# A change to a kernel

A Trainium2 kernel in raw Bass. Each change is traced through the code before it is run; then its result is given, and at the end why.

## The inputs

From the reference program:

~~~python
D_MODEL = 1024
BATCH = 1
SEQ = 512
DEPTH = 2
N_MEM = 256
RMS_EPS = 1e-6
N_SUBNORMS = 6
ML_HEADS = 4
ML_QK_DIM = D_MODEL // 2 // ML_HEADS
ML_V_DIM = D_MODEL // ML_HEADS
ML_CHUNK = 64
ML_GATE_CAP = 15.0
ML_IN_WIDTH = 2 * ML_HEADS * ML_QK_DIM + 2 * D_MODEL + 2 * ML_HEADS
SB_HEADS = 16
SB_HEAD_DIM = D_MODEL // SB_HEADS
SB_BLOCK = 128
XA_HEADS = 4
XA_HEAD_DIM = D_MODEL // XA_HEADS
D_FF = -(-8 * D_MODEL // (3 * 256)) * 256
N_ML_LAYERS = (DEPTH + 1) // 2
N_SB_LAYERS = DEPTH // 2
DEPTH_2 = 1
N_META = 16
HGRN_HEAD_V = 128
HGRN_WIDTH = D_MODEL // 2
HGRN_HEADS = HGRN_WIDTH // HGRN_HEAD_V
HGRN_EXPAND = 128
HGRN_KDIM = HGRN_HEADS * HGRN_EXPAND
CHUNK = 64
POOL_WINDOWS = (2, 4, 8, 16)
POOL_GROUPS = len(POOL_WINDOWS)
POOL_WIDTH = D_MODEL // 2
POOL_GROUP_DIM = POOL_WIDTH // POOL_GROUPS
D_FF_2 = 2816
CONV_WIDTH = 3
EPS = 1e-6
LOG_FLOOR = 1e-30
SPLITS = (HGRN_KDIM, HGRN_KDIM, HGRN_WIDTH, HGRN_WIDTH, POOL_WIDTH, D_MODEL, D_MODEL)
def setup_inputs(seed=0):
    out = dict(first_inputs(seed))
    for name, value in second_inputs(seed + 1).items():
        if name != "x":
            out[name + "_2"] = value
    return out
def setup_inputs(seed=0):
    import zlib
    import numpy as np
    out = dict(_drawn_inputs(seed))
    spreads = {}
    factors = {'ml_head_gain': 2.762,
     'meta_tokens_2': 2.862,
     'mix_norm_post_2': 3.044,
     'hgrn_out_norm_2': 5.481,
     'pool_scale_2': 4.024,
     'ffn_norm_post_2': 3.34,
     'ffn_conv_b_2': 8.0}
    for name, (base, spread) in spreads.items():
        noise = np.random.default_rng([zlib.crc32(name.encode()), seed]).standard_normal(out[name].shape)
        drawn = base * np.exp(spread * noise) if base else spread * noise
        out[name] = __import__('jax').numpy.asarray(drawn.astype(out[name].dtype))
    for name, factor in factors.items():
        out[name] = (out[name] * factor).astype(out[name].dtype)
    return out
~~~

## The kernel

This version passes the check below. Parts that the changes do not touch are left out, as marked.

~~~python
from contextlib import ExitStack
import numpy as np
import concourse.bass as bass
from concourse import mybir
from concourse.alu_op_type import AluOpType as ALU
F32 = mybir.dt.float32
F32R = mybir.dt.float32r
I32 = mybir.dt.int32
ACT = mybir.ActivationFunctionType
AX = mybir.AxisListType
P = 128
D = 1024
DT = D // P
S = 512
META = 16
N = S + META
# ... lines 17 to 23 left out
SB_H, SB_D = 16, 64
XA_H, XA_D = 4, 256
# ... lines 26 to 29 left out
RING = 4
# ... lines 31 to 50 left out
class Signal:
    def __init__(self, sem):
        self.sem, self.n = sem, 0
    def up(self, by=1):
        self.n += by
        return self.sem, by
    def now(self):
        return self.sem, self.n
    def at(self, n):
        return self.sem, n
# ... lines 61 to 63 left out
        self.at = -(-nc.sbuf_base // 64) * 64
    def place(self, name, shape, dt=F32, over=None):
        size = 4 * int(np.prod(shape[1:]))
        at = self.at if over is None else over
# ... lines 68 to 71 left out
CONST = {}
_at = 0
for _n, _w in (("ident", P), ("ones", P), ("neg_ones", P), ("neg_suffix", P), ("causal", P), ("strict", P),
               ("neg_fill", P), ("sel", ML_H * P), ("reset", N),
# ... lines 76 to 81 left out
def shape_constants():
# ... lines 83 to 85 left out
    put("ident", s == t)
    put("ones", 1.0)
    put("neg_ones", -1.0)
    put("neg_suffix", np.where(s >= t, -1.0, 0.0))
    put("causal", t >= s)
    put("strict", t > s)
    put("neg_fill", np.where(t > s, 0.0, -1e30))
# ... lines 93 to 96 left out
    for n, b in enumerate(LEVELS):
# ... lines 98 to 103 left out
ONE = [(META, N)]
TWO = [(0, HALF), (HALF, N)]
WIDE = [(0, S)]
MEM_PART = [(0, MEM)]
XS = slice(META, N)
G0 = META - 4
GW = N - G0
# ... lines 111 to 116 stand in the diff
    assert units.shape[0] == UNITS
    ctx = ExitStack()
    with ctx:
        pe, act, dve, pool, sp = nc.tensor, nc.scalar, nc.vector, nc.gpsimd, nc.sync
        m = Map(nc)
        sb = m.place
        sem = lambda name: Signal(ctx.enter_context(nc.semaphore(name)))
        x = sb("x", [P, DT, N])
        y_wide = m.at
        u_hi = sb("u_hi", [P, DT, N], F32R)
        u_lo = sb("u_lo", [P, DT, N], F32R)
# ... lines 128 to 151 left out
        ps = ctx.enter_context(nc.psum_tensor("ps", [P, 8, 512], F32))
        def area(at, *shape):
            size = int(np.prod(shape))
            assert at + size <= ARENA
            v = arena[:, at:at + size]
            if len(shape) == 2:
                return v.rearrange("p (a b) -> p a b", b=shape[1])
            if len(shape) == 3:
                return v.rearrange("p (a b c) -> p a b c", b=shape[1], c=shape[2])
            return v
        def halves(name, at, *shape):
            assert at + int(np.prod(shape)) <= ARENA
            v = sb(name, [P, *shape], F32R, over=arena_at + 4 * at)
            return v[(slice(None),) * (1 + len(shape))]
        tmp = area(tmp_at, 4, N)
        const = lambda name: consts[:, slice(*CONST[name])]
        ident, ones = const("ident"), const("ones")
# ... lines 169 to 174 left out
        ones_row = lambda n: const("ones")[0:n, 0:1].broadcast_to([n, S])
        flat = ps[:, :, :].rearrange("p b n -> p (b n)")
        ml_qT, ml_kT, ml_og = area(0, 4, S), area(2048, 4, S), area(8192, 8, S)
        ml_v = area(12288, 4, D)
        M_bc, floor_bc = area(16384, 4, S), area(18432, 4, S)
        gw, gb = area(20480, DT, 36), area(20480 + DT * 36, 4)
        sel_all = area(20480 + DT * 36 + 4, ML_H * P)
        gw_hi, gw_lo = (halves(f"gw{n}", 21504 + n * DT * 36, DT, 36) for n in range(2))
# ... lines 183 to 185 left out
        ml_w = area(4096, 2, SPAN)
        ml_h = area(22528, 4, S)
        den = [acc[:, 0:S], rstd_y[:, 0:S]]
        y_mix = area(0, 8, S)
        mem_in = area(4096, DT, MEM)
        m_hi, m_lo = halves("m_hi", 6144, DT, MEM), halves("m_lo", 8192, DT, MEM)
        rstd_m, m_sum, m_sq = tmp[:, 3, 0:MEM], tmp[:, 2, 0:MEM], tmp[:, 0:2, 0:MEM]
        xa_kT, xa_v, xa_qT = area(10240, DT, MEM), area(12288, 2, D), area(14336, 8, S)
        Pn, pT = area(3072, 8, MEM), area(5120, 4, S)
# ... lines 195 to 206 stand in the diff
        f, vp, q_hg, iT, g_hg = (proj[:, 4 * n:4 * n + 4, :] for n in range(5))
        flat_hn = lambda n: area(n * HN, HN)
        kT_hg, aT_hg, low_f = area(5 * HN, 4, N), area(6 * HN, 4, N), area(6 * HN, HN)
        work = 7 * HN
        masks = area(work, len(LEVELS), P).bitcast(I32)
        reset, inv = area(work + 896, N), area(work + 896 + N, 4, META)
        pool_w_sb = area(work + 1488, 4, P)
        bufs, _a = {}, work + 2000
        for name, size in (("e0", 1024), ("e1", 1024), ("a0", 1024), ("a1", 1024), ("sc", 1024), ("state", 512),
                           ("i_tok", 512), ("k_tok", 512), ("k_s", 1024)):
            bufs[name] = area(_a, size)
# ... lines 218 to 223 left out
        low = vecs[:, len(VEC) * DT + 4 * HALF_VEC["lower"]:len(VEC) * DT + 4 * HALF_VEC["lower"] + 4]
        sg = area(7 * HN, 16, N)
        y_mix2 = area(2 * DT * N, DT, N)
        landed = [sem(f"unit_landed{j}") for j in range(LAND)]
        unit_hi, unit_lo, unit_done = sem("unit_hi"), sem("unit_lo"), sem("unit_multiplied")
        x_loaded = [sem(f"x_loaded{n}") for n in range(DT // 2)]
        vecs_loaded, consts_loaded, gates_loaded, mem_loaded, mix_loaded, stored = (
            sem(n) for n in ("vecs_loaded", "consts_loaded", "gates_loaded", "mem_loaded", "mix_loaded", "out_stored"))
        full = [sem(f"bank{b}_full") for b in range(8)]
        emptied = [sem(f"bank{b}_emptied") for b in range(8)]
        act_own, dve_own, pool_own = sem("act_own"), sem("dve_own"), sem("pool_own")
        eps_set = sem("eps_set")
        x_new, u_hi_at, u_lo_at, x_sq, x_sum, rstd_at = (sem(n) for n in ("x_new", "u_hi", "u_lo", "x_squared", "x_summed", "rstd"))
        y_sum, rstd_y_at = sem("y_summed"), sem("rstd_y")
        mem_hi_at, mem_lo_at, mem_sq_at, mem_sum_at, rstd_m_at = (sem(n) for n in ("mem_hi", "mem_lo", "mem_squared", "mem_summed", "rstd_mem"))
        o_hi_at, o_lo_at = sem("mixed_hi"), sem("mixed_lo")
        ml_gate_v, ml_gate_s, ml_gw_hi, ml_gw_lo = (sem(n) for n in ("ml_gate_dve", "ml_gate_act", "ml_gw_hi", "ml_gw_lo"))
        ml_og_at, ml_arg, ml_exp, ml_s, ml_den, ml_h_at, ml_sq, ml_r, ml_gated, ml_scaled = (
# ... lines 242 to 249 stand in the diff
            sem(n) for n in ("hg_qk", "hg_i", "hg_k_copied", "hg_args", "hg_exp_k", "hg_exp_q", "hg_keys", "hg_queries", "hg_scores", "hg_i_tok",
                             "hg_k_tok", "hg_state", "hg_ends", "hg_o", "hg_o_squared", "hg_rstd", "hg_gated"))
        sg_at, z_at, b_hi_at, b_lo_at = (sem(n) for n in ("sg", "z", "branch_hi", "branch_lo"))
        holder = {}
        ready_at, emptied_at, emptied_by, banks_at = {}, {}, {}, {}
        def holds(name, banks, ready):
            s = emptied[banks[0]]
            s.n += 1
            ready_at[name], emptied_at[name], emptied_by[name], banks_at[name] = ready, (s.sem, s.n), (s.sem, 1), banks
            for b in banks:
                holder[b] = emptied_at[name]
        def u_rhs(k, c0, c1):
            return u_hi[:, k, c0:c1], u_lo[:, k, c0:c1]
# ... lines 263 to 268 left out
        def u_tok(k, b):
            cols = slice(META + b * P, META + (b + 1) * P)
            return u_hi[:, k, cols], u_lo[:, k, cols]
# ... lines 272 to 277 left out
        def tensor_engine():
# ... lines 279 to 283 left out
            def tile(u, q, k, rhs, parts, banks, first, last):
# ... lines 285 to 287 left out
                hi = w_hi[:, u % RING, q * P:(q + 1) * P]
                lo = w_lo[:, u % RING, q * P:(q + 1) * P]
                for h, (w, which) in enumerate(((hi, 0), (hi, 1), (lo, 0))):
# ... lines 291 to 358 left out
            def mlstm():
# ... lines 360 to 418 left out
                pe.wait_ge(*o_lo_at.at(8))
                outputs("ml_out", SQUARE, u_rhs, ONE, four)
            def attend_memory(l):
# ... lines 422 to 437 left out
                for i in range(2):
# ... lines 439 to 449 left out
                    for j in range(2):
                        h, B0 = 2 * i + j, 4 * j
                        pe.wait_ge(*xa_p.at(4 * l + h + 1))
                        for n in range(2):
                            await_empty([B0 + 2 + n])
                            for b in range(4):
                                ins = pe.transpose(ps[:, B0 + 2 + n, b * P:(b + 1) * P], Pn[:, 4 * j + b, n * P:(n + 1) * P], ident)
# ... lines 457 to 489 left out
            def stick_breaking():
                head(3, "sb_q", SQUARE, four, 3)
                outputs("sb_q", SQUARE, u_rhs, ONE, four, 3)
                outputs("sb_k", SQUARE, u_rhs, ONE, four)
                columns("sb", rstd[:, XS], 4, 7)
                by_token("sb_v", u_tok, 4)
                await_empty(range(8))
# ... lines 497 to 552 stand in the diff
                of_tile = lambda v, h, c: v[:, (h * nt + c) * T:(h * nt + c + 1) * T]
                levels = [B for B in LEVELS if B <= T]
                before = (0, 4, 11)[n_pass]
                if n_pass == 0:
                    await_empty(range(8))
                pe.wait_ge(*hg_qk.at(n_pass + 1))
                for c in range(nt):
# ... lines 560 to 577 left out
                for c in range(nt):
                    t = tiles_before + c
                    for bank, src, waits in ((4, o_hg, (hg_i.at(n_pass + 1), hg_it.at(t))), (5, ac[0], (hg_ke.at(2 * n_pass + 1), hg_kt.at(t)))):
                        for w_ in waits:
                            pe.wait_ge(*w_)
                        for h in range(HG_H):
                            ins = pe.transpose(ps[0:T, bank, h * P:(h + 1) * P], of_tile(src, h, c), ident)
# ... lines 585 to 605 left out
            def mix():
# ... lines 607 to 626 left out
                pe.wait_ge(*o_lo_at.at(24))
# ... lines 628 to 639 left out
        def scalar_engine():
            table = act.preload_act_table_set
            def hi_to(n):
                while unit_hi.n < min(n, UNITS):
# ... lines 644 to 647 left out
                    act.activation(w_hi[:, u % RING, :], w_land[:, u % LAND, :], ACT.Copy).then_inc(*unit_hi.up())
            def rsqrt_mean(name, parts, width, dst, raised):
                for b, (c0, c1) in enumerate(parts):
                    act.wait_ge(*ready_at[name, b])
                    act.activation(dst[:, c0:c1], ps[:, banks_at[name, b][0], 0:c1 - c0], ACT.Ln, bias=eps[:, 0:1],
                                   scale=1.0 / width).then_inc(*emptied_by[name, b])
# ... lines 654 to 656 left out
                act.activation(dst[:, a:z], dst[:, a:z], ACT.Exp, scale=-0.5).then_inc(*raised.up())
            def norm_step(n, k):
# ... lines 659 to 664 left out
                act.activation(u_hi[:, k, a:z], x[:, k, a:z], ACT.Copy, scale=col(gain, k)).then_inc(*u_hi_at.up())
# ... lines 666 to 690 left out
            def tokens(name, b, g, v_tok):
                act.wait_ge(*ready_at[name, g, b])
                act.activation(v_tok[:, b, g * 4 * P:(g + 1) * 4 * P], ps[:, 4 * g + b, :], ACT.Copy,
                               scale=rT[:, b:b + 1]).then_inc(*emptied_by[name, g, b])
            def mlstm():
# ... lines 696 to 749 left out
                for h in range(ML_H):
                    act.wait_ge(*ready_at["ml_bc", h, 1])
                    act.activation(floor_bc[:, h, :], ps[:, banks_at["ml_bc", h, 1][0], :], ACT.Copy).then_inc(*emptied_by["ml_bc", h, 1])
                for i in range(2):
                    for j in range(2):
                        h = 2 * i + j
                        act.wait_ge(*ml_arg.at(h + 1))
                        act.activation(ml_w[:, j, :], ml_w[:, j, :], ACT.Exp, scale=-1.0).then_inc(*ml_exp.up())
                    for j in range(2):
                        h, B0 = 2 * i + j, 3 * j
                        act.wait_ge(*ready_at["ml_den", h])
                        if i:
                            act.wait_ge(*o_lo_at.at(2 * h - 2))
                        act.activation(den[j], ps[:, B0, :], ACT.Abs).then_inc(*emptied_by["ml_den", h])
# ... lines 764 to 768 left out
                        act.activation(den[j], ps[:, 6 + j, :], ACT.Ln, bias=eps[:, 0:1], scale=1.0 / ML_DV).then_inc(*emptied_by["ml_ss", h])
                        act.wait_ge(*emptied_at["ml_ss", h])
                        act.activation(den[j], den[j], ACT.Exp, scale=-0.5).then_inc(*ml_r.up())
                    for n in range(4):
                        kk = 4 * i + n
                        act.wait_ge(*ml_scaled.at(kk + 1))
                        act.activation(u_hi[:, kk, XS], ml_h[:, n, :], ACT.Copy).then_inc(*o_hi_at.up())
                memory_load(0)
                y_out(0, "ml_out", SQUARE, y_mix, ONE, lambda o: memory_steps(0, o))
            def memory_load(l):
                act.wait_ge(*o_lo_at.at(8 * l + 8))
                act.dma_start(mem_in, memT.rearrange("(k p) n -> p k n", p=P)).then_inc(*mem_loaded.up(16))
            def memory_steps(l, o):
                if not 3 <= o < 7:
                    return
                for k in (2 * o - 6, 2 * o - 5):
                    if k == 0:
                        act.wait_ge(*mem_loaded.at(16 * (l + 1)))
                    act.activation(m_hi[:, k, :], mem_in[:, k, :], ACT.Copy, scale=col("mem", k)).then_inc(*mem_hi_at.up())
# ... lines 788 to 790 left out
            def attend_memory(l):
                n = 3 * l + 1
                scale = XA_D ** -0.5
# ... lines 794 to 812 left out
                for i in range(2):
                    for j in range(2):
# ... lines 815 to 818 left out
                        for b in range(4):
                            ins = act.activation(Pn[:, 4 * j + b, :], ps[:, B0 + b // 2, (b % 2) * MEM:(b % 2 + 1) * MEM], ACT.Exp,
                                                 bias=mx[:, 4 * j + b:4 * j + b + 1], scale=scale, accum_out=sm[:, 4 * j + b:4 * j + b + 1])
                        ins.then_inc(*emptied_by["xa_s", l, h])
                    for j in range(2):
# ... lines 824 to 827 left out
                        act.activation(pT[:, 2 * j + 1, :], ps[:, B0 + 3, :], ACT.Copy).then_inc(*emptied_by["xa_pT", l, h, 1])
                    for j in range(2):
                        h, B0 = 2 * i + j, 4 * j
                        for n_ in range(2):
                            act.wait_ge(*ready_at["xa_o", l, h, n_])
                            act.activation(u_hi[:, 2 * h + n_, XS], ps[:, B0 + n_, :], ACT.Copy).then_inc(*o_hi_at.up())
                y_out(3 * l + 1, f"xa_o{l}", SQUARE, y_mix, ONE)
                y_rstd(3 * l + 1, ONE)
            def ffn(i):
# ... lines 837 to 842 left out
                for o in range(2 * FT):
# ... lines 844 to 853 left out
                    else:
                        act.wait_ge(*hid_at.at(FT * i + f_ + 1))
                        act.activation(hid_hi[:, f_, :], tmp[:, 2 * (f_ % 2) + 1, 0:S], ACT.Copy).then_inc(*hid_hi_at.up())
                y_out(p, f"down{i}", DOWN, y_ffn, WIDE)
                y_rstd(p, ONE)
            def stick_breaking():
# ... lines 860 to 862 left out
                        hi_after(name, SQUARE, o)
                table("natural_log_exp_and_others")
                for j in range(8):
                    hi_to(UNIT["sb_v"] + j + LEAD + 1)
                    if j % 4 == 3:
                        if j == 3:
# ... lines 869 to 913 stand in the diff
                W, w = nt * T, HG_H * nt * T
                by_head = lambda v: v[:, 0:w].rearrange("p (h t) -> p h t", h=HG_H)
                levels = [B for B in LEVELS if B <= T]
                before, tiles_before = (0, 4, 11)[n_pass], (0, 1, 3)[n_pass]
                b_ = f[:, :, c0:c0 + W]
                if n_pass:
# ... lines 920 to 922 left out
                act.activation(by_head(o_hg), iT[:, :, c0:c0 + W], ACT.Copy).then_inc(*hg_i.up())
                for n, B in enumerate(levels):
                    e_, hb = ee[n % 2], B // 2
                    own = by_head(e_).rearrange("p h (n b) -> p h n b", b=B)
                    act.wait_ge(*hg_arg.at(before + n_pass + n + 1))
                    act.activation(own[:, :, :, 0:hb], own[:, :, :, 0:hb], ACT.Exp, scale=-1.0).then_inc(*hg_eA.up())
                    act.activation(own[:, :, :, hb:B], own[:, :, :, hb:B], ACT.Exp).then_inc(*hg_eB.up())
                last = b_.rearrange("p h (c t) -> p h c t", t=T)[:, :, :, T - 1:T]
                act.wait_ge(*hg_arg.at(before + n_pass + len(levels) + 1))
                act.activation(ee[0][:, 0:w], ee[0][:, 0:w], ACT.Exp).then_inc(*hg_eA.up())
                act.activation(decay_all[:, 0:HG_H * nt].rearrange("p (h c o) -> p h c o", h=HG_H, o=1), last, ACT.Exp)
                act.activation(by_head(ee[1]), b_, ACT.Exp).then_inc(*hg_eB.up())
                for c in range(nt):
                    t = tiles_before + c
                    for bank, dst, raised in ((4, i_tok, hg_it), (5, k_tok, hg_kt)):
# ... lines 938 to 940 left out
                        act.activation(dst[0:T, :], ps[0:T, bank, :], ACT.Copy).then_inc(*raised.up())
                act.wait_ge(*ready_at["hg_o", tiles_before + nt - 1])
                flat_o = o_hg[:, 0:w]
                if nt > 1:
                    act.activation(flat_o.rearrange("p (c m) -> p c m", c=nt), ps[:, 6:6 + nt, 0:HG_H * T], ACT.Copy).then_inc(*hg_o.up())
                else:
                    act.activation(flat_o, ps[:, 6, 0:w], ACT.Copy).then_inc(*hg_o.up())
                act.wait_ge(*hg_o.now())
                act.activation(ee[0][:, 0:w], flat_o, ACT.Square).then_inc(*hg_osq.up())
                for c in range(nt):
                    s0, s1 = c * HG_H * T, (c + 1) * HG_H * T
                    act.wait_ge(*ready_at["hg_ss", n_pass, c])
                    act.activation(ee[1][:, s0:s1], ps[:, 2 + c, 0:s1 - s0], ACT.Ln, bias=eps[:, 0:1], scale=1.0 / P).then_inc(*act_own.up())
                act.wait_ge(*act_own.now())
                act.activation(ee[1][:, 0:w], ee[1][:, 0:w], ACT.Exp, scale=-0.5).then_inc(*hg_r.up())
            def mix():
# ... lines 957 to 964 left out
                act.activation(gam, gam, ACT.Exp).then_inc(*mix_exp.up())
                hi_to(UNIT["mix_in"] + RING + 2)
                rsqrt_mean(("x", 6), TWO, D, rstd, rstd_at)
                for o in range(20):
                    hi_after("mix_in", PAIRS[:20], o)
                    if o == 4:
                        table("sigmoid_and_others")
                        act.wait_ge(*emptied_at["mix_in", 3])
                        act.activation(flat_hn(5), flat_hn(0), ACT.Sigmoid, scale=-1.0).then_inc(*mix_sig.up())
                        act.wait_ge(*mix_sig.now())
                        act.activation(flat_hn(0), flat_hn(0), ACT.Sigmoid).then_inc(*mix_sig.up())
                    if o == 8:
                        table("natural_log_exp_and_others")
                        act.wait_ge(*mix_clip.at(2))
                        act.activation(low_f, low_f, ACT.Ln).then_inc(*mix_log.up())
                        act.wait_ge(*mix_clip.at(3))
                        act.activation(flat_hn(0), flat_hn(0), ACT.Ln).then_inc(*mix_log.up())
# ... lines 982 to 993 left out
                for o in range(16):
# ... lines 995 to 997 left out
                    if o < 8:
                        act.activation(b_hi[:, o, :], aT_hg[:, o, :] if o < 4 else vp[:, o - 4, :], ACT.Copy).then_inc(*b_hi_at.up())
                for o in range(16):
                    hi_after("mix_branch", BRANCH, o)
                    if o % 2:
                        act.wait_ge(*z_at.at(o // 2 + 1))
                        act.activation(u_hi[:, o // 2, :], sq[:, 1, :], ACT.Copy).then_inc(*o_hi_at.up())
# ... lines 1005 to 1014 left out
        def vector_engine():
            def own():
                dve.wait_ge(*dve_own.now())
            def low_step(n, k):
# ... lines 1019 to 1021 left out
                dve.scalar_tensor_tensor(u_lo[:, k, a:z], x[:, k, a:z], col(gain, k), u_hi[:, k, a:z].bitcast(F32),
                                         ALU.mult, ALU.subtract).then_inc(*u_lo_at.up())
            def add(p, y, k, cols=XS):
                if k == 0:
                    dve.wait_ge(*rstd_y_at.at(p + 1))
                dve.scalar_tensor_tensor(y[:, k, :], y[:, k, :], col(POST[p], k), rstd_y[:, cols], ALU.mult, ALU.mult).then_inc(*dve_own.up())
                own()
                dve.tensor_tensor(x[:, k, cols], x[:, k, cols], y[:, k, :], ALU.add).then_inc(*x_new.up())
# ... lines 1030 to 1065 left out
            def mlstm():
# ... lines 1067 to 1126 left out
                for i in range(2):
# ... lines 1128 to 1169 left out
                    for n in range(4):
                        kk = 4 * i + n
                        dve.wait_ge(*o_hi_at.at(kk + 1))
                        dve.tensor_tensor(u_lo[:, kk, XS], ml_h[:, n, :], u_hi[:, kk, XS].bitcast(F32), ALU.subtract).then_inc(*o_lo_at.up())
                y_out(0, "ml_out", y_mix, META, S, lambda o: memory_steps(0, o))
            def memory_steps(l, o):
# ... lines 1176 to 1178 left out
                for k_ in [k - 1] * (k > 0) + [k] + [k + 1] * (k == DT - 2):
                    dve.wait_ge(*mem_hi_at.at(8 * l + k_ + 1))
                    dve.scalar_tensor_tensor(m_lo[:, k_, :], mem_in[:, k_, :], col("mem", k_), m_hi[:, k_, :].bitcast(F32),
                                             ALU.mult, ALU.subtract).then_inc(*mem_lo_at.up())
            def attend_memory(l):
                n, p = 3 * l + 1, 3 * l
                scale = XA_D ** -0.5
                def x_step(k):
# ... lines 1187 to 1191 left out
                    if k:
# ... lines 1193 to 1195 left out
                        dve.tensor_tensor(acc[:, XS], acc[:, XS], sq[:, k % 2, XS], ALU.add).then_inc(*x_sum.up())
# ... lines 1197 to 1212 left out
                for i in range(2):
                    for j in range(2):
# ... lines 1215 to 1219 left out
                        dve.tensor_reduce(m_, ps[:, B0:B0 + 2, :].rearrange("p c (b n) -> p (c b) n", n=MEM), AX.X, ALU.max).then_inc(*dve_own.up())
                        own()
                        dve.tensor_scalar(m_, m_, -scale, None, ALU.mult).then_inc(*xa_max.up())
                    for j in range(2):
# ... lines 1224 to 1226 left out
                        dve.reciprocal(s_, s_).then_inc(*dve_own.up())
# ... lines 1228 to 1233 left out
                    for j in range(2):
                        h, B0 = 2 * i + j, 4 * j
                        for n_ in range(2):
                            dve.wait_ge(*o_hi_at.at(8 + 16 * l + 2 * h + n_ + 1))
                            dve.tensor_tensor(u_lo[:, 2 * h + n_, XS], ps[:, B0 + n_, :], u_hi[:, 2 * h + n_, XS].bitcast(F32),
                                              ALU.subtract).then_inc(*emptied_by["xa_o", l, h, n_])
                y_out(3 * l + 1, f"xa_o{l}", y_mix, META, S)
            def ffn(i):
                n, p = (2, 5, 7)[i], (2, 5, 7)[i]
                prenorm(n, y_mix2 if i == 2 else y_mix, slice(0, N) if i == 2 else XS)
                rs, name = rstd[:, XS], f"up{i}"
                for o in range(2 * FT):
# ... lines 1246 to 1253 left out
                    elif o % 2 == 0:
                        gt = tmp[:, 2 * (f_ % 2), 0:GW]
                        for (c0, c1), b in zip(GATE_PARTS, banks_at[name, o]):
# ... lines 1257 to 1262 left out
                        dve.tensor_scalar(c, lag(0), tap(2), tap(3), ALU.mult, ALU.add).then_inc(*dve_own.up())
                        own()
                        dve.scalar_tensor_tensor(c, lag(1), tap(1), c, ALU.mult, ALU.add).then_inc(*dve_own.up())
                        own()
                        dve.scalar_tensor_tensor(c, lag(2), tap(0), c, ALU.mult, ALU.add).then_inc(*conv_at.up())
                    else:
# ... lines 1269 to 1273 left out
                        dve.tensor_tensor(hid_lo[:, f_, :], w, hid_hi[:, f_, :].bitcast(F32), ALU.subtract).then_inc(*hid_lo_at.up())
                y_out(p, f"down{i}", y_ffn, META, S)
            def stick_breaking():
                prenorm(3, y_ffn)
                for o in range(DT):
                    scaled("sb_q", o, sb_qT[:, o, :], ONE, SB_D ** -0.5)
                for o in range(DT):
                    scaled("sb_k", o, sb_kT[:, o, :], ONE)
                rstd_columns("sb", 4)
                for g in range(2):
# ... lines 1284 to 1311 stand in the diff
                by_head = lambda v: v[:, 0:w].rearrange("p (h t) -> p h t", h=HG_H)
                by_tile = lambda v: v[:, 0:w].rearrange("p (h c t) -> p h c t", h=HG_H, t=T)
                tile4 = lambda v: v.rearrange("p h (c t) -> p h c t", t=T)
                q_, k_, b_ = (v[:, :, c0:c0 + W] for v in (q_hg, kT_hg, f))
                sc3 = sc[0:T, 0:w].rearrange("p (g t) -> p g t", t=T)
                in_banks = lambda bank: ps[0:T, bank:bank + nt, 0:HG_H * T].rearrange("p c (h t) -> p (c h) t", t=T) if nt > 1 else                     ps[0:T, bank, 0:HG_H * T].rearrange("p (h t) -> p h t", t=T)
# ... lines 1318 to 1320 left out
                if n_pass == 0:
                    own()
# ... lines 1323 to 1331 left out
                def level_args(n):
# ... lines 1333 to 1338 left out
                    dve.tensor_tensor(blk(by_head(e_)), blk(b_), blk(b_)[:, :, :, hb - 1:hb].broadcast_to([P, HG_H, W // B, B]),
                                      ALU.subtract).then_inc(*hg_arg.up())
                level_args(0)
                for n, B in enumerate(levels):
# ... lines 1343 to 1356 left out
                    else:
                        dve.tensor_tensor(sc3, diagonal, bc(ident[0:T, 0:T]), ALU.mult).then_inc(*hg_sc.up())
# ... lines 1359 to 1362 left out
                dve.tensor_tensor(by_tile(ee[0]), last.broadcast_to([P, HG_H, nt, T]), tile4(b_), ALU.subtract).then_inc(*hg_arg.up())
# ... lines 1364 to 1368 left out
                for c in range(nt):
# ... lines 1370 to 1373 left out
                    for h in range(HG_H):
# ... lines 1375 to 1377 left out
                        else:
                            dve.scalar_tensor_tensor(state[:, hs], state[:, hs], decay_all[:, dc:dc + 1], ps[:, c, hs], ALU.mult, ALU.add).then_inc(*hg_st.up())
                flat_o = o_hg[:, 0:w]
                dve.wait_ge(*hg_r.at(n_pass + 1))
                dve.tensor_tensor(flat_o, flat_o, ee[1][:, 0:w], ALU.mult).then_inc(*dve_own.up())
# ... lines 1383 to 1387 left out
            def mix():
# ... lines 1389 to 1393 left out
                dve.tensor_tensor(gam, low, low, ALU.subtract).then_inc(*mix_gam.up())
                dve.wait_ge(*mix_exp.at(1))
                dve.reciprocal(lb, gam).then_inc(*dve_own.up())
                own()
                dve.tensor_tensor(gam, gam, lb, ALU.mult).then_inc(*dve_own.up())
                own()
                dve.tensor_tensor(lb, gam, gam, ALU.subtract).then_inc(*dve_own.up())
                own()
                dve.tensor_scalar(lb, lb, 0.0, 1.0, ALU.max, ALU.min).then_inc(*dve_own.up())
                own()
                dve.tensor_scalar(lb1, lb, -1.0, 1.0, ALU.mult, ALU.add).then_inc(*dve_own.up())
                own()
                dve.wait_ge(*rstd_at.at(7))
                def pool_sums(gi, width):
                    src, d, n = vp[:, gi, :], 1, 0
                    dve.wait_ge(*emptied_at["mix_in", 4 + gi])
                    while d < width:
# ... lines 1411 to 1413 left out
                        dve.tensor_tensor(dst[:, d:N], src[:, d:N], src[:, 0:N - d], ALU.add).then_inc(*dve_own.up())
                        src, d, n = dst, 2 * d, n + 1
                def pool_means(gi, width):
# ... lines 1417 to 1420 left out
                    dve.tensor_scalar(src[:, META:N], src[:, META:N], 1.0 / width, None, ALU.mult).then_inc(*dve_own.up())
                    own()
                    dve.tensor_tensor(src, src, vp[:, gi, :], ALU.subtract).then_inc(*mix_pool.up())
# ... lines 1424 to 1605 left out
def pack(*tile_lists):
    flat = [t for ts in tile_lists for t in ts]
    blank = np.zeros((P, P), np.float32)
    flat = [blank if t is None else t for t in flat]
# ... lines 1610 to 1651 left out
    full = [a["norm_gains"][l, n] for l in range(2) for n in range(6)]
# ... lines 1653 to 1668 left out
~~~

## The check

Each version is built for the chip and then run in the instruction-level simulator with its race detector on. The run must end, and the outputs must be finite and agree with the reference within bounds. A version can fail by a data race, a semaphore race, a deadlock, NaN or inf, wrong values, a read of memory that it has not written, or a refusal by the build. The simulator fills memory that was never written with NaN and refuses most reads of bytes that still belong to an earlier tile. The race detector takes semaphore waits and drains, with what follows from them, as order. Queue order serves between TensorE's matmuls and transposes, except in the row-tile case below; on another engine it does not order a compute instruction's write after an earlier compute instruction's read, whatever the distance. It also counts as data races, when nothing orders them, two engines on one PSUM bank and 32-partition quadrant, reads included; two matmuls from different row tiles of one tiling mode into one bank and quadrant; and two Pool instructions in which different Q7 cores both read or both write the same 16 partitions, the cores being counted from each operand's start partition. A wait on an engine's compute instruction covers its earlier compute instructions. Most reads of SBUF or PSUM bytes last written under another tensor's name are refused, padding included.

## Change 1, to the kernel above

~~~diff
--- before.py
+++ after.py
@@ -111,6 +111,9 @@
 GATE_PARTS = [(G0, G0 + GW // 2), (G0 + GW // 2, N)]
 AT = (0, 512, 1024, 896)
 SPAN = 1280
+SB_PS, SB_AT = (1024, 128, 512, 0), (768, 128, 512, 0)
+SB_PART = ((0, 768), (768, 1280))
+SB_PS_PART = ((0, 768), (1024, 1536))
 PRE = [("g00", ONE), ("g02", ONE), ("g04", ONE), ("g10", ONE), ("g12", ONE), ("g14", ONE), ("mix_pre", TWO), ("ffn_pre", TWO)]
 POST = ["g01", "g03", "g05", "g11", "g13", "g15", "mix_post", "ffn_post"]
 def build(nc, units, xT, memT, vecs_d, gates_w, gates_b, pool_w, conv_d, consts_d, masks_d, out):
@@ -195,12 +198,14 @@
         mx, sm = tmp[:, 0, 0:8], tmp[:, 1, 0:8]
         sb_qT, sb_kT = area(0, 8, S), area(4096, 8, S)
         sb_v = area(12288, 4, D)
-        sp_, aT_sb = area(16384, 2, SPAN), area(18944, 2, SPAN)
+        sp_ = area(16384, 2, SPAN)
+        aT_of = lambda h, i: area((18944, 10752)[i % 2] if h == 0 else 20224, SPAN)
         sp_hi, sp_lo = halves("sp_hi", 8192, 2, SPAN), halves("sp_lo", 21504, 2, SPAN)
+        sb_fill = halves("sb_fill", 24064, 3 * P)
         sums_c = sb("sums_c", [P, 4 * P], F32R, over=acc_at)
-        neg_ones, neg_suffix, ident_r, neg_fill = (sums_c[:, n * P:(n + 1) * P] for n in range(4))
-        scores = lambda h: flat[:, 3 * 512 * h:3 * 512 * h + SPAN]
-        block = lambda h, b, skip=0: flat[:, 3 * 512 * h + AT[b] + skip:3 * 512 * h + AT[b] + S - b * P]
+        neg_ones, neg_suffix, ident_r = (sums_c[:, n * P:(n + 1) * P] for n in range(3))
+        scores = lambda h, part: flat[:, 3 * 512 * h + SB_PS_PART[part][0]:3 * 512 * h + SB_PS_PART[part][1]]
+        block = lambda h, b, skip=0: flat[:, 3 * 512 * h + SB_PS[b] + skip:3 * 512 * h + SB_PS[b] + S - b * P]
         HN = HG_H * N
         b_hi, b_lo = halves("b_hi", 2 * HN, DT, N), halves("b_lo", 4 * HN, DT, N)
         proj = area(0, 20, N)
@@ -242,8 +247,8 @@
             sem(n) for n in ("ml_og", "ml_args", "ml_decays", "ml_weights", "ml_den", "ml_h", "ml_h_squared", "ml_h_rstd", "ml_h_gated", "ml_h_scaled"))
         xa_max, xa_exp, xa_p, xa_p0, xa_p1 = (sem(n) for n in ("xa_max", "xa_exp", "xa_weights", "xa_wT0", "xa_wT1"))
         hid_at, silu_at, hid_hi_at, hid_lo_at, conv_at = (sem(n) for n in ("hid", "gate_act", "hid_hi", "hid_lo", "gate_conv"))
-        sb_c, sb_ab, sb_sp, sb_hi_at, sb_lo_at, sb_a0, sb_a = (
-            sem(n) for n in ("sb_consts", "sb_log1p", "sb_softplus", "sb_hi", "sb_lo", "sb_weights0", "sb_weights"))
+        sb_c, sb_ab, sb_lo_at, sb_a0, sb_a = (
+            sem(n) for n in ("sb_consts", "sb_log1p", "sb_lo", "sb_weights0", "sb_weights"))
         mix_gam, mix_exp, mix_sig, mix_clip, mix_log, mix_pool, mix_g = (
             sem(n) for n in ("mix_bound", "mix_exp", "mix_sigmoid", "mix_clipped", "mix_logs", "mix_pooled", "mix_g"))
         hg_qk, hg_i, hg_ks, hg_arg, hg_eA, hg_eB, hg_k, hg_q, hg_sc, hg_it, hg_kt, hg_st, hg_ke, hg_o, hg_osq, hg_r, hg_end = (
@@ -497,56 +502,58 @@
                 pe.wait_ge(*sb_c.at(1))
                 def z(h, i):
                     R = slice(64 * h, 64 * h + 64)
-                    for b in range(4):
+                    if i:
+                        pe.wait_ge(*sb_a0.at(2 * (i - 1) + h + 1))
+                    for b in (3, 1, 2, 0):
                         if i and b == 0:
-                            pe.wait_ge(*sb_a0.at(2 * (i - 1) + h + 1))
-                        if i and b == 1:
                             pe.wait_ge(*sb_a.at(2 * (i - 1) + h + 1))
-                        ins = pe.matmul(block(h, b), sb_kT[R, i, b * P:(b + 1) * P], sb_qT[R, i, b * P:S],
-                                        start=b != 3, stop=False, skip_group_check=True)
+                        pe.matmul(block(h, b), sb_kT[R, i, b * P:(b + 1) * P], sb_qT[R, i, b * P:S],
+                                  start=b != 1, stop=False, skip_group_check=True)
+                        if b != 3:
+                            fill_ = sb_fill[:, 0:2 * P] if b == 1 else sb_fill[:, P:3 * P]
+                            at = 3 * 512 * h + SB_PS[3 if b == 1 else b]
+                            ins = pe.matmul(flat[:, at:at + 2 * P], ident_r, fill_, start=False, stop=False, skip_group_check=True)
                     ins.then_inc(*full[3 * h].up())
                     ready_at["sb_z", 2 * i + h] = full[3 * h].now()
                 def sums(h, i):
-                    pe.wait_ge(*sb_lo_at.at(2 * i + h + 1))
+                    at = 2 * i + h
+                    pe.wait_ge(*sb_lo_at.at(2 * at + 1))
+                    for b in (3, 2, 1, 0):
+                        for j in range(3, b, -1):
+                            for part in (sp_hi, sp_lo):
+                                pe.matmul(block(h, b, (j - b) * P), neg_ones, part[:, h, SB_AT[j]:SB_AT[j] + S - j * P],
+                                          start=False, stop=False, skip_group_check=True)
+                        if b == 0:
+                            pe.wait_ge(*sb_lo_at.at(2 * at + 2))
+                        for part in (sp_hi, sp_lo):
+                            ins = pe.matmul(block(h, b), neg_suffix, part[:, h, SB_AT[b]:SB_AT[b] + S - b * P],
+                                            start=False, stop=part is sp_lo, skip_group_check=True)
+                        if b < 2:
+                            ins.then_inc(*full[3 * h + 1].up())
+                            ready_at["sb_sums", at, 1 - b] = full[3 * h + 1].now()
+                def times_v(i):
+                    pe.wait_ge(*sb_a.at(2 * i + 2))
+                    if i >= 2:
+                        pe.wait_ge(*o_lo_at.at(8 + i - 1))
                     for b in range(4):
-                        for part in (sp_hi, sp_lo):
-                            for j in range(3, b, -1):
-                                pe.matmul(block(h, b, (j - b) * P), neg_ones, part[:, h, AT[j]:AT[j] + S - j * P],
-                                          start=False, stop=False, skip_group_check=True)
-                            pe.matmul(block(h, b), neg_suffix, part[:, h, AT[b]:AT[b] + S - b * P],
-                                      start=False, stop=False, skip_group_check=True)
-                        ins = pe.matmul(block(h, b)[:, 0:P], ident_r, neg_fill, start=False, stop=True, skip_group_check=True)
-                    ins.then_inc(*full[3 * h + 1].up())
-                    ready_at["sb_sums", 2 * i + h] = full[3 * h + 1].now()
-                def times_v(h, i, blocks):
-                    if 0 in blocks:
-                        pe.wait_ge(*sb_a.at(2 * i + h + 1))
-                        if i and h == 0:
-                            pe.wait_ge(*o_lo_at.at(8 + i))
-                    for b in blocks:
-                        ins = pe.matmul(ps[64 * h:64 * h + 64, 6, b * P:S], sb_v[:, b, i * P + 64 * h:i * P + 64 * h + 64],
-                                        aT_sb[:, h, AT[b]:AT[b] + S - b * P], start=b == 0, stop=b == 3, skip_group_check=True)
-                    if 3 in blocks:
-                        ins.then_inc(*full[6].up())
-                        ready_at["sb_av", 2 * i + h] = full[6].now()
+                        for h in range(2):
+                            ins = pe.matmul(ps[64 * h:64 * h + 64, 6 + i % 2, b * P:S], sb_v[:, b, i * P + 64 * h:i * P + 64 * h + 64],
+                                            aT_of(h, i)[:, SB_AT[b]:SB_AT[b] + S - b * P], start=b == 0, stop=b == 3, skip_group_check=True)
+                    ins.then_inc(*full[6 + i % 2].up())
+                    ready_at["sb_av", i] = full[6 + i % 2].now()
                 z(0, 0)
                 z(1, 0)
-                sums(0, 0)
                 for i in range(SB_H // 2):
                     more = i + 1 < SB_H // 2
+                    sums(0, i)
                     if more:
                         z(0, i + 1)
-                        times_v(0, i, (0, 1))
-                        sums(1, i)
-                        times_v(0, i, (2, 3))
+                    if i:
+                        times_v(i - 1)
+                    sums(1, i)
+                    if more:
                         z(1, i + 1)
-                        times_v(1, i, (0, 1))
-                        sums(0, i + 1)
-                        times_v(1, i, (2, 3))
-                    else:
-                        sums(1, i)
-                        times_v(0, i, (0, 1, 2, 3))
-                        times_v(1, i, (0, 1, 2, 3))
+                times_v(SB_H // 2 - 1)
                 pe.wait_ge(*o_lo_at.at(16))
                 outputs("sb_out", SQUARE, u_rhs, ONE, four)
             def hgrn(n_pass, nt, T, first):
@@ -869,45 +876,53 @@
                             act.wait_ge(*emptied_at["sb", "columns"])
                         for b in (1, 3):
                             tokens("sb_v", b, j // 4, sb_v)
-                for n, name in enumerate(("neg_ones", "neg_suffix", "ident", "neg_fill")):
-                    ins = act.activation(sums_c[:, n * P:(n + 1) * P], const(name), ACT.Copy)
+                for n, name in enumerate(("neg_ones", "neg_suffix", "ident")):
+                    act.activation(sums_c[:, n * P:(n + 1) * P], const(name), ACT.Copy)
+                for n in range(3):
+                    ins = act.activation(sb_fill[:, n * P:(n + 1) * P], const("neg_fill" if n < 2 else "ident"), ACT.Copy, scale=1.0 if n < 2 else 0.0)
                 ins.then_inc(*sb_c.up())
-                def softplus(h, i):
-                    v, at = sp_[:, h, :], 2 * i + h
-                    act.wait_ge(*ready_at["sb_z", at])
+                def abs_exp(h, i):
+                    act.wait_ge(*ready_at["sb_z", 2 * i + h])
                     if i:
-                        act.wait_ge(*ready_at["sb_sums", at - 2])
-                    act.activation(v, scores(h), ACT.Abs).then_inc(*act_own.up())
+                        act.wait_ge(*ready_at["sb_sums", 2 * i + h - 2, 1])
+                    for n, (a, z_) in enumerate(SB_PART):
+                        act.activation(sp_[:, h, a:z_], scores(h, n), ACT.Abs).then_inc(*act_own.up())
+                    for n, (a, z_) in enumerate(SB_PART):
+                        v = sp_[:, h, a:z_]
+                        act.wait_ge(*act_own.at(act_own.n - 1))
+                        act.activation(v, v, ACT.Exp, scale=-1.0).then_inc(*act_own.up())
+                def log1p(h, i):
                     act.wait_ge(*act_own.now())
-                    act.activation(v, v, ACT.Exp, scale=-1.0).then_inc(*act_own.up())
-                    act.wait_ge(*act_own.now())
-                    act.activation(v, v, ACT.Ln, bias=1.0).then_inc(*sb_ab.up())
-                def upper(h, i):
-                    act.wait_ge(*sb_sp.at(2 * i + h + 1))
-                    act.activation(sp_hi[:, h, :], sp_[:, h, :], ACT.Copy).then_inc(*sb_hi_at.up())
+                    for a, z_ in SB_PART:
+                        v = sp_[:, h, a:z_]
+                        act.activation(v, v, ACT.Ln, bias=1.0).then_inc(*sb_ab.up())
                 def weights(h, i):
                     at = 2 * i + h
-                    act.wait_ge(*ready_at["sb_sums", at])
-                    if i:
-                        act.wait_ge(*ready_at["sb_av", at - 2])
-                    act.activation(aT_sb[:, h, 0:512], scores(h)[:, 0:512], ACT.Exp).then_inc(*sb_a0.up())
-                    act.activation(aT_sb[:, h, 512:SPAN], scores(h)[:, 512:SPAN], ACT.Exp).then_inc(*sb_a.up())
-                for h in range(2):
-                    softplus(h, 0)
-                    upper(h, 0)
-                weights(0, 0)
+                    old = i - 2 if h == 0 else i - 1
+                    if old >= 0:
+                        act.wait_ge(*ready_at["sb_av", old])
+                    for n, ((a, z_), raised) in enumerate(zip(SB_PART, (sb_a0, sb_a))):
+                        act.wait_ge(*ready_at["sb_sums", at, n])
+                        act.activation(aT_of(h, i)[:, a:z_], scores(h, n), ACT.Exp).then_inc(*raised.up())
+                def out_hi(i):
+                    act.wait_ge(*ready_at["sb_av", i])
+                    act.activation(u_hi[:, i, XS], ps[:, 6 + i % 2, :], ACT.Copy).then_inc(*o_hi_at.up())
+                abs_exp(0, 0)
+                log1p(0, 0)
+                abs_exp(1, 0)
                 for i in range(SB_H // 2):
                     more = i + 1 < SB_H // 2
+                    weights(0, i)
+                    log1p(1, i)
                     if more:
-                        softplus(0, i + 1)
+                        abs_exp(0, i + 1)
+                        log1p(0, i + 1)
                     weights(1, i)
                     if more:
-                        upper(0, i + 1)
-                        softplus(1, i + 1)
-                        weights(0, i + 1)
-                        upper(1, i + 1)
-                    act.wait_ge(*ready_at["sb_av", 2 * i + 1])
-                    act.activation(u_hi[:, i, XS], ps[:, 6, :], ACT.Copy).then_inc(*o_hi_at.up())
+                        abs_exp(1, i + 1)
+                    if i:
+                        out_hi(i - 1)
+                out_hi(SB_H // 2 - 1)
                 memory_load(1)
                 y_out(3, "sb_out", SQUARE, y_mix, ONE, lambda o: memory_steps(1, o))
             def hgrn(n_pass, nt, T, c0):
@@ -1284,28 +1299,38 @@
                     for b in (0, 2):
                         tokens("sb_v", b, g, sb_v)
                 def softplus(h, i):
-                    v = sp_[:, h, :]
-                    dve.wait_ge(*sb_ab.at(2 * i + h + 1))
-                    dve.scalar_tensor_tensor(v, scores(h), 0.0, v, ALU.max, ALU.add).then_inc(*dve_own.up())
+                    def chunk(n):
+                        a, z_ = SB_PART[n]
+                        return [t[:, h, a:z_] for t in (sp_, sp_hi, sp_lo)]
+                    def value(n):
+                        v = chunk(n)[0]
+                        dve.wait_ge(*sb_ab.at(2 * (2 * i + h) + n + 1))
+                        dve.scalar_tensor_tensor(v, scores(h, n), 0.0, v, ALU.max, ALU.add).then_inc(*dve_own.up())
+                    def upper(n):
+                        own()
+                        dve.tensor_copy(chunk(n)[1], chunk(n)[0]).then_inc(*dve_own.up())
+                    def lower(n):
+                        v, hi, lo = chunk(n)
+                        dve.tensor_tensor(lo, v, hi.bitcast(F32), ALU.subtract).then_inc(*sb_lo_at.up())
+                    value(0)
+                    upper(0)
+                    value(1)
                     own()
-                    for b in range(4):
-                        d = v[:, AT[b]:AT[b] + P]
-                        ins = dve.tensor_tensor(d, d, const("strict"), ALU.mult)
-                    ins.then_inc(*sb_sp.up())
-                def lower(h, i):
-                    dve.wait_ge(*sb_hi_at.at(2 * i + h + 1))
-                    dve.tensor_tensor(sp_lo[:, h, :], sp_[:, h, :], sp_hi[:, h, :].bitcast(F32), ALU.subtract).then_inc(*sb_lo_at.up())
-                for h in range(2):
-                    softplus(h, 0)
-                    lower(h, 0)
+                    lower(0)
+                    upper(1)
+                    own()
+                    lower(1)
+                def out_lo(i):
+                    dve.wait_ge(*o_hi_at.at(16 + i + 1))
+                    dve.tensor_tensor(u_lo[:, i, XS], ps[:, 6 + i % 2, :], u_hi[:, i, XS].bitcast(F32), ALU.subtract).then_inc(*o_lo_at.up())
+                softplus(0, 0)
                 for i in range(SB_H // 2):
+                    softplus(1, i)
                     if i + 1 < SB_H // 2:
                         softplus(0, i + 1)
-                        lower(0, i + 1)
-                        softplus(1, i + 1)
-                        lower(1, i + 1)
-                    dve.wait_ge(*o_hi_at.at(16 + i + 1))
-                    dve.tensor_tensor(u_lo[:, i, XS], ps[:, 6, :], u_hi[:, i, XS].bitcast(F32), ALU.subtract).then_inc(*o_lo_at.up())
+                    if i:
+                        out_lo(i - 1)
+                out_lo(SB_H // 2 - 1)
                 y_out(3, "sb_out", y_mix, META, S, lambda o: memory_steps(1, o))
             def hgrn(n_pass, nt, T, c0, first):
                 W, w = nt * T, HG_H * nt * T
~~~

### Trace

1. The diff, hunk by hunk.
   - Constants: `SB_PS`, `SB_AT`, `SB_PART`, `SB_PS_PART` give new PSUM and SBUF offsets for the four key blocks.
   - Buffers: `aT_of` replaces `aT_sb`, with a second h=0 slot at 10752. `sb_fill` is new at 24064. `sums_c` loses its fourth quarter. `scores` takes a part.
   - Semaphores: `sb_sp` and `sb_hi_at` go.
   - PE: `z` adds the mask early, `sums` signals per part, and `times_v` handles both heads and alternates banks 6 and 7.
   - ACT: `abs_exp`, `log1p`, `weights`, `out_hi`.
   - DVE: `softplus` takes over the upper copy; `out_lo` is delayed by one.

2. Geometry. Block widths are 512, 384, 256, 128 for b=0..3.
   - In PSUM, b=3 is 0..128 and b=1 is 128..512 (bank 0), b=2 is 512..768 (bank 1), and b=0 is 1024..1536 (bank 2). For h=1 the same sits in banks 3, 4, 5. No block crosses a bank.
   - In SBUF, 0..128, 128..512, 512..768 and 768..1280 tile SPAN exactly. Part 0 is 768 wide on both sides and part 1 is 512. The maps agree.

3. Space.
   - `sp_` is 16384..18944, aT is 18944..20224 and 20224..21504, and `sp_lo` is 21504..24064.
   - `sp_hi` ends at 10752, so the odd slot 10752..12032 fits below `sb_v` at 12288.
   - `sb_fill` is 24064..24448; `ml_h` already reaches 24576, so ARENA covers it.
   - The value of `tmp_at` is left out. The aT slots keep the arena name for write and read; `sb_fill` is written and read under its own name.

4. Does the written-bit logic still hold in `z`? Order is 3, 1, 2, 0 with `start=b != 1`.
   - b=3 clears bank 0 and writes 0..128. b=1 finds clear bits at 128..512 and overwrites. b=2 and b=0 start their own banks.
   - The Trainium skill's PSUM page says a start clears the whole bank's bits on its quadrants, and a later flagless matmul overwrites where clear; that is exactly used here.
   - Fills with `start=False` then add: after b=1 to 0..256 (two `neg_fill` copies, the first 128 columns of b=3 and of b=1), after b=2 to 512..768 and after b=0 to 1024..1280 (`neg_fill`, then zeros from `scale=... 0.0`). Every diagonal block gets its mask once.

5. Does masking before the softplus change values? A masked entry is about -1e30. Abs gives 1e30, `Exp, scale=-1.0` gives 0, Ln with bias 1 gives 0, and max(z, 0)+0 is 0. The removed `strict` multiply gave the same zero. The sums then add nothing at masked entries, and the last Exp gives 0. No inf forms. `sb_c` rises after the last `sb_fill` copy and covers the earlier ACT copies; PE waits on it before `z`.

6. Could PE write bank 2 while DVE still reads it? In `sums`, b=0 runs j=3,2,1 into bank 2 after only `sb_lo_at.at(2 * at + 1)`.
   - DVE order is value(0), upper(0), value(1), `own()`, lower(0). Thus the first `sb_lo` comes after value(1), which read bank 2, has completed.
   - The `neg_suffix` matmul for b=0 needs chunk 1 and follows the wait at `2 * at + 2`. Blocks 3, 2, 1 read only chunk 0.

7. Counts. DVE runs softplus for at=0, 1, 2, 3, ... 15, two `sb_lo` each; ACT's log1p order is the same, two `sb_ab` each, and value(n) waits `2*at+n+1`. For at=0: 1, 2; at=7: 15, 16; at=15: 31, 32. In `abs_exp`, with act_own at k, the Abs pair gives k+1, k+2. The first Exp waits k+1 and raises k+3, the second waits k+2. `log1p` waits on both Exps.

8. Reuse of `sp_`, `sp_hi`, `sp_lo`. abs_exp(h,i) waits `ready_at["sb_sums", 2*i+h-2, 1]`, after all PE reads of the halves; PE had waited on both lowers, so DVE's reads are covered too. DVE's next copies wait on `sb_ab`, inheriting this chain. That also orders DVE's own write after its earlier read.

9. Score banks. z(0,i+1) waits `sb_a0` before banks 0 and 1 and `sb_a` before bank 2. ACT's part-1 Exp may read bank 2 while PE fills banks 0 and 1, which is allowed. Of head 0's banks, ACT's part-0 Exp overlaps PE writes only to bank 2. The head-0 banks and head-1 banks never mix, so the two 64-row tiles never share a bank.

10. Output banks. times_v(i) uses bank 6+i%2. times_v(2) waits `o_lo` 9, which is out_lo(0) after the 8 of the mLSTM; times_v(7) waits 14, out_lo(5). out_lo(i) waits `o_hi` 16+i+1, after 8 mLSTM and 8 memory raises, so ACT and DVE take turns. Heads write different quadrants, so each head's start leaves the other intact.
    - aT slots: weights(0,i) waits av(i-2), weights(1,i) waits av(i-1), matching two slots and one.

11. Can the queues lock?
    - Trip 0: sums(0,0) needs softplus(0,0). ACT's weights(0,0) then frees z(0,1); log1p(1,0) follows and lets sums(1,0) run; weights(1,0) frees z(1,1).
    - Trip 1: weights(0,1), z(0,2), times_v(0) with `sb_a` 2 already reached, then sums(1,1) after log1p(1,1). weights(1,1) needs av(0), which PE issued before sums(1,1).
    - Trip 3: times_v(2) needs out_lo(0), from DVE trip 1, which needs out_hi(0), from ACT trip 1.
    - Last: times_v(7) needs weights(1,7) and out_lo(5); then out_hi(7), out_lo(7), and PE's `o_lo` 16. All are reachable.

12. Handing over. PE's `o_lo` 16 covers bank 7 as well as 6, and times_v(7)'s `sb_a` 16 covers banks 0 to 5, before `sb_out`. Bank 7's earlier use is closed by `await_empty(range(8))`.

13. New operands. DVE's `tensor_copy` writes F32R in SBUF from F32; its result feeds the subtract after `own()`. The fill matmul pairs F32R with F32R at 256 columns in one bank. Legal by what is printed.

14. Forecast. The riskiest new access is the early b=0 accumulation into bank 2; value(1) ahead of `lower(0)` orders it after DVE's read. No fault survives the walk, with a small remainder for the unseen `tmp_at` and the DVE rounding to F32R. The version should pass.

Verdict before the run: it passes the check (chance of passing: 88 in 100).

### Result

The version passed the check. It also gave the right result on a Trainium2 chip.

## Why change 1 passed

A near version failed with a data race:

~~~text
PsumBankConflict: PSUM bank conflict (core 0): PE WRITE(ps) and the earlier DVE READ(ps) both use PSUM bank 2, partitions 0-31, and nothing orders them: the earlier instruction is DVE instruction #415 and engine PE is only synchronized with DVE instructions through #414.
[cut]
~~~

From that version to this one:

~~~diff
--- before.py
+++ after.py
@@ -1300,12 +1300,25 @@
                         tokens("sb_v", b, g, sb_v)
                 def softplus(h, i):
-                    for n, (a, z_) in enumerate(SB_PART):
-                        v, hi, lo = (t[:, h, a:z_] for t in (sp_, sp_hi, sp_lo))
+                    def chunk(n):
+                        a, z_ = SB_PART[n]
+                        return [t[:, h, a:z_] for t in (sp_, sp_hi, sp_lo)]
+                    def value(n):
+                        v = chunk(n)[0]
                         dve.wait_ge(*sb_ab.at(2 * (2 * i + h) + n + 1))
                         dve.scalar_tensor_tensor(v, scores(h, n), 0.0, v, ALU.max, ALU.add).then_inc(*dve_own.up())
+                    def upper(n):
                         own()
-                        dve.tensor_copy(hi, v).then_inc(*dve_own.up())
-                        own()
+                        dve.tensor_copy(chunk(n)[1], chunk(n)[0]).then_inc(*dve_own.up())
+                    def lower(n):
+                        v, hi, lo = chunk(n)
                         dve.tensor_tensor(lo, v, hi.bitcast(F32), ALU.subtract).then_inc(*sb_lo_at.up())
+                    value(0)
+                    upper(0)
+                    value(1)
+                    own()
+                    lower(0)
+                    upper(1)
+                    own()
+                    lower(1)
                 def out_lo(i):
                     dve.wait_ge(*o_hi_at.at(16 + i + 1))
~~~

The tightest place is bank 2 for head 0 (bank 5 for head 1). In `sums`, b = 0 accumulates into that bank with `neg_ones` after only `pe.wait_ge(*sb_lo_at.at(2 * at + 1))`, while DVE's `value(1)` reads the same bank through `scores(h, 1)`.

The first `sb_lo_at` increment comes from `lower(0)`. In this version `value(1)` raises `dve_own`, then `own()` waits for it, then `lower(0)` is issued. So the count PE waits for implies that the read of bank 2 has finished.

The near version looped over the parts: part 0's `sb_lo_at` was raised by an instruction that comes before part 1's `scalar_tensor_tensor` in DVE's queue. PE then had only the first increment behind it when b = 0 began. The message fits: a PE write against a DVE read in bank 2, with PE synchronized only through `#414`, one instruction before the reader `#415`. Likely `#414` is the first `sb_lo_at` subtract and `#415` the part-1 read, since the message prints no source line.

The deciding rule, one bank and 32-partition quadrant for two engines needs an order, is in the message and in the PSUM page of the Trainium skill, which makes an actual overlap a hardware error. The near version was not run on a chip as far as is shown.

The trace in hindsight. Step 6 decided it: it named bank 2, the early wait and the DVE order that puts value(1) before the first `sb_lo`, exactly where the near version broke.

Step 11 is incomplete in "Trip 1: weights(0,1), z(0,2), times_v(0)": the order it gives is right, but it leaves out that PE's trip 1 begins with sums(0,1), which needs softplus(0,1) and which weights(0,1) follows. No lock results. In the same step, "DVE trip 1" and "ACT trip 1" for out_lo(0) and out_hi(0) are right.

Step 3 left `tmp_at` open and inferred the room from `ml_h`, which ends at 24576, past 24448. Step 12 rested on unprinted readers of bank 7 before `await_empty(range(8))`. The pass settles, for the build and the simulator, the placement and the DVE write to F32R; the stated chip result supports them there.

To carry over. When a consumer's wait is split into parts, check that the semaphore for the first part is raised only after every read of any PSUM bank that the consumer writes on that wait, not just the reads of that part's own data.
